# A change to a kernel

A Trainium2 kernel in Tile. Each change is traced through the code before it is run; then its result is given, and at the end why.

## The inputs

From the reference program:

~~~python
D_MODEL = 2048
BATCH = 1
SEQ = 512
DEPTH = 1
CONV_WIDTH = D_MODEL // 2
CONV_K = 3
HEAD_DIM = 128
ATTN_WIDTH = D_MODEL // 2
N_HEADS = ATTN_WIDTH // HEAD_DIM
D_FF = 4 * D_MODEL
BLOCK_Q = 128
EPS = 1e-6
SPLIT_SIZES = (CONV_WIDTH, CONV_WIDTH, CONV_WIDTH,
               ATTN_WIDTH, ATTN_WIDTH, ATTN_WIDTH,
               N_HEADS, D_MODEL, D_MODEL)
IN_COLS = sum(SPLIT_SIZES)
SPLIT_POINTS = tuple(int(v) for v in np.cumsum(SPLIT_SIZES)[:-1])
kernel_name = "hybrid_conv_fox_gated_block"
_drawn_inputs = setup_inputs
def setup_inputs(seed: int = 0) -> dict:
    key = jax.random.key(seed)
    ks = jax.random.split(key, 14)
    nrm = jax.random.normal
    x = nrm(ks[0], (BATCH, SEQ, D_MODEL), jnp.float32)
    g_mix = 1.0 + 0.02 * nrm(ks[1], (DEPTH, D_MODEL), jnp.float32)
    w_in = nrm(ks[2], (DEPTH, D_MODEL, IN_COLS), jnp.float32) * D_MODEL ** -0.5
    b_f = 2.0 + 0.5 * nrm(ks[3], (DEPTH, N_HEADS), jnp.float32)
    b_gate = 0.02 * nrm(ks[4], (DEPTH, 2 * D_MODEL), jnp.float32)
    conv_w = nrm(ks[5], (DEPTH, CONV_K, CONV_WIDTH), jnp.float32) * CONV_K ** -0.5
    w_conv_out = nrm(ks[6], (DEPTH, CONV_WIDTH, D_MODEL), jnp.float32) * CONV_WIDTH ** -0.5
    w_attn_out = nrm(ks[7], (DEPTH, ATTN_WIDTH, D_MODEL), jnp.float32) * ATTN_WIDTH ** -0.5
    w_mix_out = nrm(ks[8], (DEPTH, D_MODEL, D_MODEL), jnp.float32) * D_MODEL ** -0.5
    g_mlp = 1.0 + 0.02 * nrm(ks[9], (DEPTH, D_MODEL), jnp.float32)
    w_ff1 = nrm(ks[10], (DEPTH, D_MODEL, D_FF), jnp.float32) * D_MODEL ** -0.5
    w_ff2 = nrm(ks[11], (DEPTH, D_FF, D_MODEL), jnp.float32) * D_FF ** -0.5
    g_final = 1.0 + 0.02 * nrm(ks[12], (D_MODEL,), jnp.float32)
    return {"x": x, "g_mix": g_mix, "w_in": w_in, "b_f": b_f, "b_gate": b_gate,
            "conv_w": conv_w, "w_conv_out": w_conv_out, "w_attn_out": w_attn_out,
            "w_mix_out": w_mix_out, "g_mlp": g_mlp, "w_ff1": w_ff1, "w_ff2": w_ff2,
            "g_final": g_final}
def setup_inputs(seed=0):
    import zlib
    import numpy as np
    out = dict(_drawn_inputs(seed))
    spreads = {}
    factors = {'g_mix': 2.867, 'b_gate': 8.0, 'g_mlp': 11.716, 'g_final': 8.474}
    for name, (base, spread) in spreads.items():
        noise = np.random.default_rng([zlib.crc32(name.encode()), seed]).standard_normal(out[name].shape)
        drawn = base * np.exp(spread * noise) if base else spread * noise
        out[name] = __import__('jax').numpy.asarray(drawn.astype(out[name].dtype))
    for name, factor in factors.items():
        out[name] = (out[name] * factor).astype(out[name].dtype)
    return out
~~~

## The kernel

This version passes the check below. Parts that the changes do not touch are left out, as marked.

~~~python
from contextlib import ExitStack
import concourse.bass as bass
import concourse.tile as tile
from concourse import mybir
from concourse._compat import with_exitstack
from concourse.masks import make_identity
F32 = mybir.dt.float32
F32R = mybir.dt.float32r
BF16 = mybir.dt.bfloat16
AF = mybir.ActivationFunctionType
ALU = mybir.AluOpType
AX = mybir.AxisListType
P = 128
S = 512
D = 2048
KT = D // P
NT = S // P
HS = S // 2
CW = D // 2
CT = CW // P
AW = D // 2
NH = AW // P
DFF = 4 * D
EPS = 1e-6
NEG = -1.0e30
COL_K, COL_Q = 3 * CW + AW, 3 * CW
COL_AV = 3 * CW + 2 * AW
COL_F = COL_AV + AW
COL_GC = COL_F + NH
COL_GA = COL_GC + D
VW = AW // 4
V1W = (AW // 2 + NH) // 2
QSCALE = float(P) ** -0.5
WBUF, SHIFT, PAD = 33 * 64, 16, 16
ORDER = ("A11", "A12", "S4", "S2", "S3", "S1", "A22")
PLACE = {"A11": 0, "A12": 1, "S4": 2, "S2": 3, "S1": 4, "S3": 5, "A22": 6}
@with_exitstack
def tile_hybrid_block(ctx: ExitStack, tc, x, g_mix, w_in, b_f, b_gate, conv_w, w_conv_out,
# ... lines 39 to 43 left out
    const = ctx.enter_context(tc.tile_pool(name="const", bufs=1))
    stat = ctx.enter_context(tc.tile_pool(name="stat", bufs=2))
    main = ctx.enter_context(tc.tile_pool(name="main", bufs=1))
    pp = ExitStack()
    psum = pp.enter_context(tc.tile_pool(name="psum", bufs=1, space=bass.MemoryType.PSUM, reuse_waits="tile"))
    dram = ctx.enter_context(tc.tile_pool(name="dram", bufs=1, space=bass.MemoryType.DRAM))
    def phase(name):
        return tc.tile_pool(name=name, bufs=1, reuse_waits="tile")
    def bank(i, name):
        return psum.tile([P, S], F32, tag=f"p{i}", name=name)
    def pair(i, dt, name):
        return main.tile([P, 2, D], dt, tag=f"t{i}", name=name)
    def otile(shape, name, dt=F32):
        return main.tile(shape, dt, tag="o", name=name, bufs=5)
    v_d = dram.tile([NT, P, AW], F32, name="v_d")
    kq_d = dram.tile([2, NH, P, S], F32, name="kq_d")
    z_d = dram.tile([3, CT, P, S], F32, name="z_d")
    g_d = dram.tile([2, KT, P, S], F32, name="g_d")
    ys_d = dram.tile([P, 2, CT // 2, 7, HS], F32, name="ys_d")
    held_d = dram.tile([4, P, S], F32, name="held_d")
    a_d = dram.tile([CT, P, S], F32, name="a_d")
    x1_d = dram.tile([NT, P, D], F32, name="x1_d")
    s_d = [dram.tile([P, 2, 4, 7, HS], F32, name=f"s_d{i}") for i in range(DFF // 1024)]
    warm = const.tile([P, 1], F32, name="warm")
    nc.vector.memset(warm, 0.0)
    nc.scalar.activation(out=warm, in_=warm, func=AF.Square)
    ident = const.tile([P, P], F32, name="ident")
    make_identity(nc, ident)
    mhalf = const.tile([P, 1], F32, name="mhalf")
    nc.gpsimd.memset(mhalf, -0.5)
    NV = 4 * KT + 3 * CT
    cols = const.tile([P, NV], F32, name="cols")
    bf = const.tile([P, NH], F32, name="bf")
    fl = const.tile([P, NT, NH], F32, name="fl")
    gmixT, gmlpT = cols[:, 0:KT], cols[:, KT:2 * KT]
    bgT = cols[:, 2 * KT:4 * KT]
    cwT = cols[:, 4 * KT:]
    def split(src, hi, lo, one=1.0):
        nc.scalar.activation(out=hi, in_=src, func=AF.Copy, scale=one)
        nc.vector.tensor_tensor(out=lo, in0=src, in1=hi.bitcast(F32), op=ALU.subtract)
    def sub(out, a, b):
        nc.vector.tensor_tensor(out=out, in0=a, in1=b, op=ALU.subtract)
    def add(out, a, b):
        nc.vector.tensor_tensor(out=out, in0=a, in1=b, op=ALU.add)
    def parts(shape, at=0):
        q, w = shape[1:]
        return tuple(main.tile([P, WBUF], F32R, tag=tag, name=tag, bufs=2)[:, at:at + q * w]
                     .rearrange("p (q c) -> p q c", q=q) for tag in ("th", "tl"))
    otile([P, 2, V1W], "lay")
    for i in range(4):
        main.tile([P, KT // 2, V1W], F32, tag=f"x{i}", name="lay")
    main.tile([P, PAD], F32, tag="pad", name="lay")
# ... lines 96 to 98 left out
    for i in range(8):
        bank(i, "lay")
    def mm_cols(ps, Sx, hi, lo, first, extra=None):
        ps = ps[0].rearrange("p (j s) -> p j s", j=2)
        nq = hi.shape[1]
        for part in range(2):
            for q in range(nq):
# ... lines 106 to 111 left out
                for j in range(2):
                    o, js = ps[:, j, :], slice(j * P, (j + 1) * P)
                    if part == 0:
                        nc.tensor.matmul(o, hi[:, q, js], Sh, start=first and q == 0 and j == 0, stop=False,
                                         skip_group_check=True)
                        nc.tensor.matmul(o, hi[:, q, js], Sl, start=False, stop=False, skip_group_check=True)
                    else:
                        nc.tensor.matmul(o, lo[:, q, js], Sh, start=False, stop=q == nq - 1, skip_group_check=True)
    def mm_rows(ps, Sx, hi, lo, first, blocks=range(2)):
        nq, w = hi.shape[1], hi.shape[2]
        for b in blocks:
            o = ps[b][:, :w] if len(ps) == 2 else ps[0][:, b * w:(b + 1) * w]
            begin = first and (b == 0 or len(ps) == 2)
            ts = slice(b * P, (b + 1) * P)
            for part in range(2):
                for q in range(nq):
                    Sh, Sl = (e[:, ts] for e in Sx(q))
                    if part == 0:
                        nc.tensor.matmul(o, Sh, hi[:, q, :], start=begin and q == 0, stop=False, skip_group_check=True)
                        nc.tensor.matmul(o, Sl, hi[:, q, :], start=False, stop=False, skip_group_check=True)
                    else:
                        nc.tensor.matmul(o, Sh, lo[:, q, :], start=False, stop=q == nq - 1, skip_group_check=True)
    def moving(t):
        return lambda q: (t[:, 0, q, :], t[:, 1, q, :])
    free, later = [0, 1, 2, 3], []
    class Group:
        def __init__(self, view, c1, c2, w, ST, mm, banks, put, scale=1.0, extra={}):
            self.extra = extra
            self.view, self.cs, self.w, self.ST, self.mm, self.banks = view, (c1, c2), w, ST, mm, banks
            self.put, self.scale, self.at = put, scale, {}
            self.nq = view.shape[0] // (2 * P)
        def load(self, i, j):
            t = main.tile([P, self.nq, self.w], F32, tag=f"x{free[0]}", name=f"x{i}{j}")
            self.at[i, j] = free.pop(0)
            c = self.cs[j]
            src = self.view[:, c:c + self.w].rearrange("(q two p) c -> two p q c", two=2, p=P)
            nc.sync.dma_start(out=t, in_=src[i])
            return t
        def acc(self, which):
            return [bank(i, which) for i in self.banks["abcd".index(which)]]
        def run(self, ps, n, src, first):
            hi, lo = parts([P, self.nq, self.w], SHIFT if self.w == HS else 0)
            split(src, hi, lo)
            if n in self.extra:
                self.mm(ps, self.ST(n), hi, lo, first, self.extra[n])
            else:
                self.mm(ps, self.ST(n), hi, lo, first)
        def snap(self, ps, scale=1.0):
            s = otile([P, 2, self.w], "o")
            if len(ps) == 1:
                nc.scalar.activation(out=s, in_=ps[0][:, :2 * self.w].rearrange("p (b c) -> p b c", b=2), func=AF.Copy,
                                     scale=scale)
            else:
                for b in range(2):
                    nc.scalar.activation(out=s[:, b, :], in_=ps[b][:, :self.w], func=AF.Copy, scale=scale)
            return s
        def plus(self, s, ps, scale=1.0):
            if len(ps) == 1:
                pairs = [(s, ps[0][:, :2 * self.w].rearrange("p (b c) -> p b c", b=2))]
            else:
                pairs = [(s[:, b, :], ps[b][:, :self.w]) for b in range(2)]
            for o, p in pairs:
                if scale == 1.0:
                    add(o, p, o)
                else:
                    nc.vector.scalar_tensor_tensor(out=o, in0=p, scalar=scale, in1=o, op0=ALU.mult, op1=ALU.add)
        def done(self, *ij):
            free.append(self.at.pop(ij))
        def head(self, keep=False, between=lambda: None, order=((0, 0), (1, 0)), rows=lambda i: None):
            X = self.X = {}
# ... lines 182 to 190 left out
            self.plus(s1, b)
            if not keep:
                self.done(0, 0)
                self.done(1, 0)
            self.put(0, 0, s1)
        def quarters(self, *order):
            X = self.X if self.at else {}
            for ij in order:
                if ij not in self.at:
                    X[ij] = self.load(*ij)
            return X
        def tail(self):
            X = self.quarters((0, 1), (1, 1))
# ... lines 204 to 230 left out
        def tail2(self):
            X = self.quarters((0, 1), (0, 0), (1, 1), (1, 0))
# ... lines 233 to 260 left out
    def eights(t, w=S):
        return tuple(t[:, e].rearrange("p (k s) -> p k s", s=w) for e in range(2))
    def wchunk(view, k0, c0, slot):
        raw = main.tile([P, 4, S], F32, tag=f"x{slot}", name="raw")
        nc.sync.dma_start(out=raw, in_=view[k0 * P:(k0 + 4) * P, c0:c0 + S].rearrange("(q p) c -> p q c", p=P))
        hi, lo = parts([P, 4, S])
        split(raw, hi, lo)
        return hi, lo
    turns, cycle = [0], [0, 3, 2]
    def slot():
        turns[0] += 1
        return cycle[turns[0] % 3]
    def gemm_t(view, kt, c0, act, banks, consume):
        ps = [bank(i, "pt") for i in banks]
        for k0 in range(0, kt, 4):
            hi, lo = wchunk(view, k0, c0, slot())
            for j in range(4):
                js = slice(j * P, (j + 1) * P)
                for q in range(4):
                    k = k0 + q
                    xh, xl = act(k)
                    nc.tensor.matmul(ps[j], hi[:, q, js], xh, start=k == 0, stop=False)
                    nc.tensor.matmul(ps[j], hi[:, q, js], xl, start=False, stop=False)
                    nc.tensor.matmul(ps[j], lo[:, q, js], xh, start=False, stop=k == kt - 1)
        for j in range(4):
            consume(j, ps[j])
    def mm3(ps, xh, xl, hi, lo, first, last):
        nc.tensor.matmul(ps, xh, hi, start=first, stop=False)
        nc.tensor.matmul(ps, xh, lo, start=False, stop=False)
        nc.tensor.matmul(ps, xl, hi, start=False, stop=last)
    def gemm_n(view, kt, c0, act, banks, consume, toks=range(NT), between={}):
        ps = {t: bank(i, "pn") for t, i in zip(toks, banks)}
        for k0 in range(0, kt, 4):
            hi, lo = wchunk(view, k0, c0, slot())
            for t in toks:
                for q in range(4):
                    xh, xl = act(k0 + q, t)
                    mm3(ps[t], xh, xl, hi[:, q, :], lo[:, q, :], k0 + q == 0, k0 + q == kt - 1)
            between.get(k0 // 4, lambda: None)()
        for t in toks:
            consume(t, ps[t])
    def rstd_of(part, both=False):
        v = stat.tile([P, 1], F32, tag="v", name="v")
        nc.vector.tensor_reduce(out=v, in_=part, axis=AX.X, op=ALU.add)
        r = stat.tile([P, 1], F32, tag="r", name="r")
        nc.gpsimd.tensor_tensor(out=r, in0=v, in1=mhalf, op=ALU.pow)
        return (v, r) if both else r
    def square_part(src, part, junk):
        nc.scalar.activation(out=junk, in_=src, func=AF.Square, scale=D ** -0.5, accum_out=part)
    class Quarters:
        def __init__(self, ph, gT):
            self.gT = gT
            self.ST = {}
            for n in ("A11", "A12"):
                self.tiles(n)
            self.h1 = self.quad(pair(PLACE["S1"], F32, "h1"))
            self.h2 = self.quad(ph.tile([P, 2, D], F32, tag="h", name="h2"))
            self.H = {(0, 0): self.h1[:, 1], (1, 0): self.h1[:, 0], (0, 1): self.h2[:, 1], (1, 1): self.h2[:, 0]}
        def moving(self, n):
            return moving(self.ST[n])
        def quad(self, t):
            return t.rearrange("p e (q s) -> p e q s", q=KT // 2)
        def tiles(self, n):
            self.ST[n] = self.quad(pair(PLACE[n], F32R, n))
        def put(self, n, src, ts=slice(0, HS), one=1.0):
            split(src[:, :, ts], self.ST[n][:, 0, :, ts], self.ST[n][:, 1, :, ts], one)
        def turn(self, ts, cs, dgs, banks):
            n = S // (P * len(ts))
            out = []
            for c, i in zip(range(cs.start, cs.stop, n), banks):
                pt = bank(i, "ptr").rearrange("p (k s) -> p k s", k=n)
                for k in range(n):
                    for e, t in enumerate(ts):
                        nc.tensor.matmul(pt[:, k, e * P:(e + 1) * P], xin[t][:, (c + k) * P:(c + k + 1) * P], dgs[t],
                                         start=True, stop=True)
                out.append((c, pt))
            return out
        def gained(self, t, turned):
            i, ts = t // 2, slice(t % 2 * P, (t % 2 + 1) * P)
            for c, pt in turned:
                p2 = pt.rearrange("p (q two) b -> p two q b", two=2)
                g2 = self.gT[:, c:c + 4].rearrange("p (q two) -> p two q", two=2)
                for par in range(2):
                    nc.vector.tensor_tensor(out=self.H[i, par][:, c // 2:c // 2 + 2, ts], in0=p2[:, par],
                                            in1=g2[:, par].unsqueeze(2).to_broadcast([P, 2, P]), op=ALU.mult)
        def gained_both(self, i, turned):
            for c, pt in turned:
                for k in range(2):
                    o, g = self.H[i, k][:, c // 2, :], self.gT[:, c + k:c + k + 1]
                    if c % 4:
                        nc.vector.tensor_scalar(out=o, in0=pt[:, k, :], scalar1=g, scalar2=None, op0=ALU.mult)
                    else:
                        nc.scalar.activation(out=o, in_=pt[:, k, :], func=AF.Copy, scale=g)
        def sums(self):
            H = self.H
            add(H[1, 1], H[1, 0], H[1, 1])
            sub(H[1, 0], H[0, 0], H[1, 0])
            sub(H[0, 0], H[1, 1], H[0, 0])
            sub(H[0, 1], H[0, 1], H[0, 0])
            for n, h in (("S4", (0, 1)), ("S2", (0, 0)), ("S3", (1, 0)), ("S1", (1, 1))):
                self.tiles(n)
                self.put(n, H[h])
# ... lines 363 to 366 left out
    def load_rows(t, n, queues):
        w = D // n
        for i in range(n):
            queues[i % len(queues)].dma_start(out=xin[t][:, i * w:(i + 1) * w], in_=x[t * P:(t + 1) * P, i * w:(i + 1) * w])
    load_rows(0, 4, (nc.sync,))
    load_rows(1, 2, (nc.sync,))
    rows = main.tile([NV, P], F32, tag="x3", name="rows")
# ... lines 374 to 382 left out
    ss1 = const.tile([P, NT, 5], F32, name="ss1")
# ... lines 384 to 387 left out
    dgs = {t: main.tile([P, WBUF], F32, tag="th", name="dg", bufs=2)[:, :P] for t in (1, 0)}
    dgs.update((t, dg2[:, t % 2 * P:(t % 2 + 1) * P]) for t in (2, 3))
    def squares(t, n):
        w = D // n
        for i in range(n):
            square_part(xin[t][:, i * w:(i + 1) * w], ss1[:, t, i:i + 1], junk[:, i * w:(i + 1) * w])
    def factors_of(ts):
        n = len(ts)
        v, r = (stat.tile([P, 2], F32, tag=f"{k}2", name=k) for k in "vr")
        t = slice(ts[0], ts[0] + n)
        nc.gpsimd.tensor_tensor(out=v[:, :n], in0=ss1[:, t, 0], in1=ss1[:, t, 4], op=ALU.add)
        nc.gpsimd.tensor_tensor(out=r[:, :n], in0=v[:, :n], in1=mhalf.to_broadcast([P, n]), op=ALU.pow)
        for k, t in enumerate(ts):
            nc.scalar.activation(out=dgs[t], in_=ident, func=AF.Copy, scale=r[:, k:k + 1])
    nc.vector.memset(ss1[:, 2:4, 0:1], 1.0)
    squares(0, 4)
    nc.vector.tensor_scalar(out=dgs[0], in0=ident, scalar1=rstd_of(ss1[:, 0, :]), scalar2=None, op0=ALU.mult)
    Q1.gained(0, Q1.turn((0,), range(0, KT), dgs, (0, 1, 2, 5)))
    Q1.put("A11", Q1.H[0, 0], slice(0, P))
# ... lines 407 to 412 left out
    def store_v(c0, w):
        def put(i, j, v):
            c = c0 + j * w
            n = min(w, AW - c)
            nc.gpsimd.dma_start(out=v_d[2 * i:2 * i + 2, :, c:c + n].rearrange("t p c -> p t c"), in_=v[:, :, :n])
            if n < w:
                add(fl[:, 2 * i:2 * i + 2, :], v[:, :, n:], bf.unsqueeze(1).to_broadcast([P, 2, NH]))
        return put
    def store_kq(hp):
        def put(i, j, v):
            nc.gpsimd.dma_start(out=kq_d[j, 2 * hp:2 * hp + 2, :, i * HS:(i + 1) * HS].rearrange("b p c -> p b c"), in_=v)
        return put
# ... lines 425 to 427 left out
    def kq(hp, banks):
        return Group(w_in, COL_K + hp * HS, COL_Q + hp * HS, HS, Q1.moving, mm_cols, banks, store_kq(hp), QSCALE,
                     extra={"S3": "first"})
    def steady(n):
        return ((2 + n % 2,), (3 - n % 2,), (0,), (1,))
    def whole(g):
        g.head(True)
        g.tail2()
# ... lines 436 to 453 left out
    def at(name, shape=None, dt=F32):
        return pb.tile(shape or [P, S], dt, tag="at", name=name, bufs=6)
    fa = const.tile([P, NT, NH], F32, name="fa")
# ... lines 457 to 459 left out
    lf = const.tile([P, NT, NH], F32, name="lf")
    nc.vector.tensor_scalar(out=lf, in0=fl, scalar1=0.0, scalar2=None, op0=ALU.min)
    nc.vector.tensor_tensor(out=lf, in0=lf, in1=fa, op=ALU.subtract)
    ut = at("ut")
# ... lines 464 to 466 left out
    pc = bank(4, "pc")
    for t in range(NT):
        nc.tensor.matmul(pc[:NH, t * P:], lf[:, t, :], ut[:, :S - t * P], start=(t == 0), stop=(t == NT - 1))
    ncT = at("ncT", [NH, S])
    nc.vector.tensor_scalar(out=ncT, in0=pc[:NH, :], scalar1=-1.0, scalar2=None, op0=ALU.mult)
    pcn = bank(5, "pcn")
    for t in range(NT):
        nc.tensor.transpose(pcn[:, t * NH:(t + 1) * NH], ncT[:, t * P:(t + 1) * P], ident[:NH, :NH])
    cn = const.tile([P, NT, NH], F32, name="cn")
    nc.vector.tensor_scalar(out=cn.rearrange("p t h -> p (t h)"), in0=pcn[:, :NT * NH], scalar1=-1.0, scalar2=None,
                            op0=ALU.mult)
    identb = const.tile([P, P], BF16, name="identb")
    nc.vector.tensor_copy(identb, ident)
    maskb = const.tile([P, P], BF16, name="maskb")
# ... lines 481 to 483 left out
    cparts = pb.tile([96, S], BF16, name="cparts")
    nc.gpsimd.memset(cparts, 0.0)
    c1 = at("c1", [NH, S])
    nc.vector.tensor_copy(cparts[0:NH, :], ncT)
    nc.vector.tensor_tensor(out=c1, in0=ncT, in1=cparts[0:NH, :], op=ALU.subtract)
    nc.vector.tensor_copy(cparts[32:32 + NH, :], c1)
    c1b = at("c1b", [NH, S], BF16)
    nc.vector.tensor_copy(c1b, c1)
    c2 = at("c2", [NH, S])
    nc.vector.tensor_tensor(out=c2, in0=c1, in1=c1b, op=ALU.subtract)
    nc.vector.tensor_copy(cparts[64:64 + NH, :], c2)
    sel = pb.tile([96, NH, P], BF16, name="sel")
    nc.gpsimd.memset(sel, 0.0)
    nc.vector.memset(warm, 1.0)
    for b in range(3):
        nc.scalar.activation(out=sel[32 * b:32 * b + NH, :, :], in_=identb[0:NH, 0:NH].unsqueeze(2).to_broadcast([NH, NH, P]),
                             func=AF.Copy, scale=warm[0:NH, :])
    mt = [0]
    def m1(name):
        mt[0] += 1
        return bank(4 + mt[0] % 4, name)
    def attend(h):
        kT, qT = at("kT"), at("qT")
        nc.sync.dma_start(out=kT, in_=kq_d[0, h])
        nc.sync.dma_start(out=qT, in_=kq_d[1, h])
        vv = at("vv", [P, NT, P])
        nc.sync.dma_start(out=vv, in_=v_d[:, :, h * P:(h + 1) * P].rearrange("t p c -> p t c"))
        o = bank(4, "o")
        for qi in range(NT):
            n = (qi + 1) * P
            qs = slice(qi * P, n)
            sc = bank(5 + 2 * (qi % 2), "sc")
            nc.tensor.matmul(sc[:, :n], qT[:, qs], kT[:, :n], start=True, stop=False)
            nc.tensor.matmul(sc[:, :n], sel[:, h, :], cparts[:, :n], start=False, stop=False)
            nc.tensor.matmul(sc[:, qs], identb, maskb, start=False, stop=True)
            nm = stat.tile([P, 1], F32, tag="nm", name="nm")
            nc.vector.tensor_reduce(out=nm, in_=sc[:, :n], axis=AX.X, op=ALU.max, negate=True)
            bias = stat.tile([P, 1], F32, tag="bias", name="bias")
            nc.vector.scalar_tensor_tensor(out=bias, in0=nm, scalar=cn[:, qi, h:h + 1], in1=cn[:, qi, h:h + 1],
                                           op0=ALU.subtract, op1=ALU.add)
            p = at("p")
            sm = stat.tile([P, 1], F32, tag="sm", name="sm")
            nc.scalar.activation(out=p[:, :n], in_=sc[:, :n], func=AF.Exp, bias=bias, accum_out=sm)
            rs = stat.tile([P, 1], F32, tag="rs", name="rs")
            nc.vector.reciprocal(out=rs, in_=sm)
            nc.vector.tensor_scalar(out=p[:, :n], in0=p[:, :n], scalar1=rs, scalar2=None, op0=ALU.mult)
            tp = bank(6, "tp")
            for ki in range(qi + 1):
                nc.tensor.transpose(tp[:, ki * P:(ki + 1) * P], p[:, ki * P:(ki + 1) * P], ident)
            pt = at("pt")
            nc.vector.tensor_copy(pt[:, :n], tp[:, :n])
            for ki in range(qi + 1):
                nc.tensor.matmul(o[:, qs], vv[:, ki, :], pt[:, ki * P:(ki + 1) * P], start=(ki == 0), stop=(ki == qi))
        ov = at("ov")
        nc.scalar.activation(out=ov, in_=o, func=AF.Copy)
        nc.gpsimd.dma_start(out=a_d[h], in_=ov)
    begin = [const.tile([P, 1], F32, name=f"begin{q}") for q in range(CT // 2)]
    for b in begin:
        nc.vector.memset(b, 1.0)
    def conv_load(q):
        tiles = []
        for e in range(2):
            t = {n: pq.tile([P, S], F32, tag=f"{n}{e}", name=n) for n in ("cb", "cc", "cv")}
            for k, n in enumerate(("cb", "cc", "cv")):
                nc.gpsimd.dma_start(out=t[n], in_=z_d[k, 2 * q + e])
            t["u"] = pq.tile([P, S + 2], F32, tag=f"u{e}", name="u")
            tiles.append(t)
        return tiles
    def conv_sums(q, tiles):
        nc.vector.memset(begin[q], 1.0)
        for e, t in enumerate(tiles):
            f, u, y = 2 * q + e, t["u"], t["cv"]
            nc.gpsimd.memset(u[:, 0:2], 0.0)
            nc.vector.scalar_tensor_tensor(out=u[:, 2:], in0=t["cv"], scalar=begin[q], in1=t["cc"], op0=ALU.mult,
                                           op1=ALU.mult)
            w = [cwT[:, i * CT + f:i * CT + f + 1] for i in range(3)]
            nc.vector.tensor_scalar(out=y, in0=u[:, 0:S], scalar1=w[0], scalar2=None, op0=ALU.mult)
            for i in (1, 2):
                nc.vector.scalar_tensor_tensor(out=y, in0=u[:, i:S + i], scalar=w[i], in1=y, op0=ALU.mult, op1=ALU.add)
            nc.vector.tensor_tensor(out=y, in0=t["cb"], in1=y, op=ALU.mult)
        even, odd, s13, s24 = tiles[0]["cv"], tiles[1]["cv"], tiles[0]["cc"], tiles[0]["cb"]
        a11, a21, a12, a22 = even[:, :HS], even[:, HS:], odd[:, :HS], odd[:, HS:]
        add(s13[:, :HS], a21, a22)
        sub(s13[:, HS:], a11, a21)
        sub(s24[:, :HS], s13[:, :HS], a11)
        sub(s24[:, HS:], a12, s24[:, :HS])
        for t, h, n, w in ((even, tiles[0]["u"], 0, HS), (odd, tiles[1]["u"], 1, S), (s13, tiles[1]["cc"], 3, S),
                           (s24, tiles[1]["cb"], 5, S)):
            split(t[:, :w], h[:, :w].bitcast(F32R), t[:, :w])
            for e, o in enumerate((h, t)):
                nc.gpsimd.dma_start(out=ys_d[:, e, q, n:n + w // HS], in_=o[:, :w].rearrange("p (n s) -> p n s", s=HS))
    def apart(i, name="S4", row=4):
        spare = bank(i, "spare")
        def extra(q, Sh, h):
            if q == row:
                nc.tensor.matmul(spare[:, :192], h[:, :P], Sh[:, :192], start=True, stop=True)
        return {name: extra}
    n = 0
    for g in (4, 2, 0, 5, 3, 1):
        def put_z(i, j, v, g=g):
            f = 4 * (g % 2) + 2 * j
            nc.gpsimd.dma_start(out=z_d[g // 2, f:f + 2, :, i * HS:(i + 1) * HS].rearrange("b p c -> p b c"), in_=v)
        if n < NH // 2:
            for h in (2 * n, 2 * n + 1):
                attend(h)
        whole(Group(w_in, g * S, g * S + HS, HS, Q1.moving, mm_cols, steady(n), put_z,
                    extra={} if n < NH // 2 else {"A11": "first", **apart(4, "S2", 0)}))
        n += 1
    ph.close()
    ph = ExitStack()
    pq = ph.enter_context(phase("pq"))
    for f in range(0, KT, 2):
        q = f // 4 if f % 4 == 0 else None
        if q is not None:
            tiles = conv_load(q)
        def put_g(i, j, v, f=f, q=q):
            one = 1.0 if q is None or (i, j) != (1, 1) else begin[q]
            for b in range(2):
                k = j * KT + f + b
                nc.scalar.activation(out=v[:, b, :], in_=v[:, b, :], func=AF.Sigmoid, bias=bgT[:, k:k + 1], scale=one)
            nc.gpsimd.dma_start(out=g_d[j, f:f + 2, :, i * HS:(i + 1) * HS].rearrange("b p c -> p b c"), in_=v)
        whole(Group(w_in, COL_GC + f * P, COL_GA + f * P, HS, Q1.moving, mm_cols, steady(n), put_g,
                    extra=apart(4, "S2", 0)))
        if q is not None:
            conv_sums(q, tiles)
        n += 1
    YS = {}
    def load_y(t, names, at):
        for e in range(2):
            nc.gpsimd.dma_start(out=t[:, e].bitcast(F32), in_=ys_d[:, e, :, at:at + len(names)])
        for e, n in enumerate(names):
            YS[n] = moving(t[:, :, :, e])
    for place, names, first in ((0, ("A11", "A12"), 0), (1, ("S1", "S3"), 3), (5, ("S2", "S4"), 5)):
        load_y(main.tile([P, 2, CT // 2, 2, HS], F32R, tag=f"t{place}", name="ys"), names, first)
    ph.close()
    ph = ExitStack()
    pc_ = ph.enter_context(phase("pc"))
    load_y(pc_.tile([P, 2, CT // 2, 1, HS], F32R, tag="y22", name="ys"), ("A22",), 2)
    cycle[:], turns[0] = [i for i in free if i != 1], 2
    def attention():
        r = []
        for i, place in enumerate((cycle[2], 1)):
            raw = main.tile([P, 4, S], F32, tag=f"x{place}", name="araw")
            nc.sync.dma_start(out=raw, in_=a_d[4 * i:4 * i + 4].rearrange("k p s -> p k s"))
            hi, lo = eights(pair((3, 2)[i], F32R, "act"))
            split(raw, hi, lo)
            r.append((hi, lo))
        return lambda k: tuple(e[:, k % 4, :] for e in r[k // 4])
    class Columns(Group):
        def load(self, i, j):
            if (1 - i, j) not in self.at:
                self.at[i, j] = main.tile([P, 2, self.nq, self.w], F32, tag=f"x{slot()}", name=f"y{j}")
            else:
                self.at[i, j] = self.at[1 - i, j]
            t, c = self.at[i, j][:, i], self.cs[j]
            src = self.view[:, c:c + self.w].rearrange("(q two p) c -> two p q c", two=2, p=P)
            nc.sync.dma_start(out=t, in_=src[i])
            return t
        def done(self, *ij):
            self.at.pop(ij)
    M, held = {}, {}
    def conv_out(c, banks):
        gates = {}
        for i, j in ((0, 0), (1, 1), (0, 1), (1, 0)):
            gates[i, j] = pc_.tile([P, 2, HS], F32, tag="hg", name="gates", bufs=4)
            k = 4 * c + 2 * j
            nc.gpsimd.dma_start(out=gates[i, j], in_=g_d[0, k:k + 2, :, i * HS:(i + 1) * HS].rearrange("k p s -> p k s"))
        if c < 3:
            held[c] = main.tile([P, 4, S], F32, tag="x1", name="held")
        def put(i, j, v):
            ts = slice(i * HS, (i + 1) * HS)
            o = held[c][:, 2 * j:2 * j + 2, ts] if c < 3 else v
            nc.vector.tensor_tensor(out=o, in0=v, in1=gates[i, j], op=ALU.mult)
            if c == 3:
                nc.gpsimd.dma_start(out=held_d[2 * j:2 * j + 2, :, ts].rearrange("k p s -> p k s"), in_=o)
        whole(Columns(w_conv_out, c * S, c * S + HS, HS, YS.get, mm_cols, tuple((b,) for b in banks), put,
                      extra={"A11": "first", "S3": "first"}))
    def attn_out(c, banks):
        if c == 3:
            held[c] = main.tile([P, 4, S], F32, tag="x1", name="held")
            nc.sync.dma_start(out=held[c], in_=held_d.rearrange("k p s -> p k s"))
        def cons_at(j, ps, held=held[c], c=c):
            g = otile([P, S], "gt")
            nc.sync.dma_start(out=g, in_=g_d[1, 4 * c + j])
            nc.vector.tensor_tensor(out=g, in0=ps, in1=g, op=ALU.mult)
            add(g, g, held[:, j, :])
            k = 4 * c + j
            for p in range(2):
                hi, lo = M[p, k // 8]
                split(g[:, p * HS:(p + 1) * HS], hi[:, k % 8, :], lo[:, k % 8, :])
        gemm_t(w_attn_out, CT, c * S, aact, banks, cons_at)
    lower, upper = range(4), range(4, 8)
    aact = attention()
    turns[0] = 2
    M[0, 0], M[1, 0] = (eights(pair(i, F32R, "m"), HS) for i in (4, 6))
    for c in (0, 1):
        conv_out(c, lower)
        attn_out(c, upper)
    conv_out(2, lower)
    conv_out(3, upper)
    M[0, 1] = eights(pair(5, F32R, "m"), HS)
    ph.close()
    ph = ExitStack()
    pc_ = ph.enter_context(phase("pm"))
    M[1, 1] = eights(pc_.tile([P, 2, D], F32R, tag="h", name="m"), HS)
    attn_out(2, lower)
    attn_out(3, upper)
    ss2 = const.tile([P, NT, 5], F32, name="ss2")
    nc.vector.memset(ss2[:, :, 4:5], EPS)
    def rows_block(*at):
        t = main.tile([P, 2, 2, S], F32, tag="x1", name="x1")
        for e, (i, c) in enumerate(at):
            nc.gpsimd.dma_start(out=t[:, e], in_=x[i * HS:(i + 1) * HS, c * S:(c + 1) * S].rearrange(
                "(t p) c -> p t c", p=P))
            X1[i, c] = t[:, e]
    def mact(k, t):
        hi, lo = M[t // 2, k // 8]
        ts = slice(t % 2 * P, (t % 2 + 1) * P)
        return hi[:, k % 8, ts], lo[:, k % 8, ts]
    def add_into(c):
        def f(t, ps):
            xs = X1[t // 2, c][:, t % 2, :]
            add(xs, ps, xs)
            square_part(xs, ss2[:, t, c:c + 1], ps)
            if t % 2:
                i = t // 2
                nc.gpsimd.dma_start(out=x1_d[2 * i:2 * i + 2, :, c * S:(c + 1) * S].rearrange("t p c -> p t c"),
                                    in_=X1[i, c])
        return f
    class Blocks:
        def __init__(self):
            self.T, self.at, self.F = {}, {}, {}
            for c in (0, 1):
                self.piece(2 * c, [(n, c) for n in ("A11", "A12", "A22", "S1")])
                self.piece(2 * c + 1, [("S2", c), ("S4", c), ("S3", c), ("A22", c + 2)])
        def piece(self, k, names):
            t = main.tile([P, 4, 2, 2, HS], F32R, tag=f"t{k}", name="ST")
            self.T[k] = t
            for e, name in enumerate(names):
                self.at[name] = (k, e)
        def moving(self, n):
            def f(q):
                k, e = self.at[n, q // 2]
                return self.T[k][:, e, 0, q % 2, :], self.T[k][:, e, 1, q % 2, :]
            return f
        def put(self, name, c, src):
            k, e = self.at[name, c]
            split(src, self.T[k][:, e, 0], self.T[k][:, e, 1])
        def turn(self, i, c, banks=(6, 7)):
            self.F[i, c] = [bank(b, "ptr").rearrange("p (two s) -> p two s", two=2) for b in banks]
            for q, pt in enumerate(self.F[i, c]):
                for par in range(2):
                    k = 2 * q + par
                    for t in range(2):
                        nc.tensor.transpose(pt[:, par, t * P:(t + 1) * P], X1[i, c][:, t, k * P:(k + 1) * P], ident)
        def gained(self, i, c):
            up, down = otile([P, 2, HS], "up"), otile([P, 2, HS], "down")
            for q, pt in enumerate(self.F[i, c]):
                for par, o in enumerate((up, down)):
                    k = 4 * c + 2 * q + par
                    nc.scalar.activation(out=o[:, q, :], in_=pt[:, par, :], func=AF.Copy, scale=gmlpT[:, k:k + 1])
            self.F[i, c] = up, down
        def split_banks(self, c):
            for par, name in enumerate(("A11", "A12")):
                k, e = self.at[name, c]
                for q, pt in enumerate(self.F[0, c]):
                    hi, lo = (self.T[k][:, e, h, q, :] for h in range(2))
                    g = gmlpT[:, 4 * c + 2 * q + par:4 * c + 2 * q + par + 1]
                    nc.scalar.activation(out=hi, in_=pt[:, par, :], func=AF.Copy, scale=g)
                    nc.vector.scalar_tensor_tensor(out=lo, in0=pt[:, par, :], scalar=g, in1=hi.bitcast(F32), op0=ALU.mult,
                                                   op1=ALU.subtract)
        def split_first(self, c):
            self.put("A11", c, self.F[0, c][0])
            self.put("A12", c, self.F[0, c][1])
        def sums(self, c):
            (a11, a12), (a21, a22) = self.F[0, c], self.F[1, c]
            self.put("A22", c, a22)
            add(a22, a21, a22)
            self.put("S1", c, a22)
            sub(a21, a11, a21)
            self.put("S3", c, a21)
            sub(a11, a22, a11)
            self.put("S2", c, a11)
            sub(a12, a12, a11)
            self.put("S4", c, a12)
    X1 = {}
    rows_block((0, 0), (1, 0))
    gemm_n(w_mix_out, KT, 0, mact, range(4), add_into(0))
    rows_block((0, 1), (1, 1))
    Q2 = Blocks()
    def first(c):
        Q2.turn(0, c)
        Q2.gained(0, c)
        Q2.split_first(c)
    def second(c):
        Q2.turn(1, c)
        Q2.gained(1, c)
    gemm_n(w_mix_out, KT, S, mact, (4, 5, 0, 1), add_into(1), between={0: lambda: first(0), 1: lambda: second(0),
                                                                       2: lambda: Q2.sums(0)})
    rows_block((0, 2), (0, 3))
    gemm_n(w_mix_out, KT, 2 * S, mact, (2, 3), add_into(2), (0, 1),
           between={0: lambda: first(1), 1: lambda: second(1), 2: lambda: Q2.sums(1)})
    def first2():
        Q2.turn(0, 2)
        Q2.gained(0, 2)
    gemm_n(w_mix_out, KT, 3 * S, mact, (4, 5), add_into(3), (0, 1), between={0: first2})
    Q2.piece(4, [("A11", 2), ("A12", 2), ("A11", 3), ("A12", 3)])
    Q2.piece(5, [(n, 2) for n in ("S2", "S4", "S3", "S1")])
    def first3():
        Q2.turn(0, 3, (4, 5))
        rows_block((1, 2), (1, 3))
    gemm_n(w_mix_out, KT, 2 * S, mact, (0, 1), add_into(2), (2, 3),
           between={0: first3, 1: lambda: Q2.split_first(2), 2: lambda: Q2.split_banks(3)})
    def sums2():
        Q2.sums(2)
        Q2.gained(0, 3)
    gemm_n(w_mix_out, KT, 3 * S, mact, (2, 3), add_into(3), (2, 3), between={0: lambda: second(2), 1: sums2})
    Q2.piece(6, [(n, 3) for n in ("S2", "S4", "S3", "S1")])
    def factors(common, r):
        ms = const.tile([P, NT], F32, name="ms")
        nc.vector.tensor_reduce(out=ms, in_=ss2, axis=AX.X, op=ALU.add)
        nc.gpsimd.tensor_tensor(out=r, in0=ms, in1=mhalf.to_broadcast([P, NT]), op=ALU.pow)
        ones = const.tile([P, P], F32, name="ones")
# ... lines 807 to 809 left out
        mean, back = (const.tile([P, 1], F32, name=n) for n in ("mean", "back"))
        nc.vector.tensor_reduce(out=mean, in_=pt[:, :NT], axis=AX.X, op=ALU.add)
        nc.gpsimd.tensor_tensor(out=common, in0=mean, in1=mhalf, op=ALU.pow)
        nc.vector.reciprocal(out=back, in_=common)
        nc.vector.tensor_scalar(out=r, in0=r, scalar1=back, scalar2=None, op0=ALU.mult)
        nc.vector.tensor_tensor(out=r, in0=r, in1=r, op=ALU.mult)
    held = []
    def put_u(g):
        quarters = {}
        def square(v, out):
            nc.scalar.activation(out=out, in_=v, func=AF.Square)
        def sums(j):
            r = pf.tile([P, 7, HS], F32, tag="r", name="r")
            if j == 0:
                nc.scalar.activation(out=r[:, 0:2], in_=held.pop(0), func=AF.Copy)
            else:
                square(quarters[0, j], r[:, 0:2])
            low = quarters[1, j]
# ... lines 828 to 833 left out
            h = pf.tile([P, 7, HS], F32R, tag="rh", name="rh")
# ... lines 835 to 839 left out
        def hold():
            c = pf.tile([P, 2, HS], F32, tag="c", name="c")
            square(quarters[0, 0], c)
            held.append(c)
        def put(i, j, v):
            nc.scalar.activation(out=v, in_=v, func=AF.Relu, scale=common)
            quarters[i, j] = v
            if (i, j) == (0, 0):
                later.append(hold)
            elif j == 0:
                later.append(lambda: sums(0))
            elif (0, 1) in quarters and (1, 1) in quarters:
                sums(1)
        return put
    def ff1(g, banks):
        return Group(w_ff1, g * S, g * S + HS, HS, Q2.moving, mm_cols, banks, put_u(g),
                     extra={"A12": "first", "S3": "first"} if g == 0 else apart(0, "S2", 0))
    ph.close()
    ph = ExitStack()
    pf = ph.enter_context(phase("pf"))
    n = turns[0] + 1
    free[:] = [cycle[(n + i) % 3] for i in range(3)] + [1]
    common, turned = const.tile([P, 1], F32, name="common"), const.tile([P, NT], F32, name="turned")
    def rest():
        second(3)
        factors(common, turned)
# ... lines 866 to 869 left out
    US = ((4, ("A11", "A12")), (5, ("S2", "S3")), (6, ("S1", "A22")), (2, ("S4",)))
    def load_sums(seg, ks, ST):
        for k in ks:
            place, names = US[k]
            t = main.tile([P, 2, 4, len(names), HS], F32R, tag=f"t{place}", name="us")
            for e in range(2):
                nc.gpsimd.dma_start(out=t[:, e].bitcast(F32), in_=s_d[seg][:, e, :, 2 * k:2 * k + len(names)])
            for e, n in enumerate(names):
                ST[n] = moving(t[:, :, :, e])
    for g in range(1, DFF // S):
        group = ff1(g, ((2 + 2 * (g % 2),), (3,), (1 if g < DFF // S - 1 else 2,), (7,)))
        group.head(True, order=((0, 0), (0, 1), (1, 0)))
        if g == DFF // S - 1:
# ... lines 883 to 891 left out
    pairs = ph.enter_context(tc.tile_pool(name="pairs", bufs=1, space=bass.MemoryType.PSUM, reuse_waits="tile"))
    xp = [pair(i, F32, "x1") for i in (0, 1)]
    x1 = [xp[t // 2][:, t % 2] for t in range(NT)]
    ss3 = const.tile([P, NT, 5], F32, name="ss3")
    nc.vector.memset(ss3[:, :, 4:5], EPS)
    NSEG, NW = DFF // 1024, 1024
    in_rows = set()
    def place(i, j, cg, e):
        t, c = 2 * i + e, 2 * cg + j
        return t, c, x1[t][:, c * S:(c + 1) * S]
    def onto_rows(i, j, cg, ps, e, r=None):
        t, c, xs = place(i, j, cg, e)
        nc.vector.scalar_tensor_tensor(out=xs, in0=ps[e], scalar=turned[:, t:t + 1] if r is None else r, in1=xs,
                                       op0=ALU.mult, op1=ALU.add)
    def finish(i, j, cg, ps, e):
        onto_rows(i, j, cg, ps, e)
        t, c, xs = place(i, j, cg, e)
        square_part(xs, ss3[:, t, c:c + 1], otile([P, S], "junk"))
    def gain(t, one):
        xs = x1[t][:, :2 * S]
        nc.vector.scalar_tensor_tensor(out=xs, in0=xs, scalar=one, in1=gf[:, :2 * S], op0=ALU.mult, op1=ALU.mult)
    class Final:
        def __init__(self, t):
            self.t, self.x = t, x1[t]
            self.v, self.r = rstd_of(ss3[:, t, :], both=True)
        def columns(self, c, q):
            cs = slice(c * S, (c + 1) * S)
            if c < 2:
                nc.scalar.activation(out=self.x[:, cs], in_=self.x[:, cs], func=AF.Copy, scale=self.r)
            else:
                nc.vector.scalar_tensor_tensor(out=self.x[:, cs], in0=self.x[:, cs], scalar=self.r, in1=gf[:, cs],
                                               op0=ALU.mult, op1=ALU.mult)
            q.dma_start(out=out[self.t * P:(self.t + 1) * P, cs], in_=self.x[:, cs])
        def all(self):
            self.columns(0, nc.sync)
            self.columns(3, nc.sync)
            self.columns(1, nc.scalar)
            self.columns(2, nc.sync)
    def residual(i, j, cg):
        c = 2 * cg + j
        old = pg.tile([P, 2, S], F32, tag="old", name="old", bufs=2)
        nc.gpsimd.dma_start(out=old, in_=x1_d[2 * i:2 * i + 2, :, c * S:(c + 1) * S].rearrange("t p c -> p t c"))
        for e in range(2):
            t, _, xs = place(i, j, cg, e)
            nc.vector.scalar_tensor_tensor(out=xs, in0=xs, scalar=turned[:, t:t + 1], in1=old[:, e], op0=ALU.mult,
                                           op1=ALU.add)
        in_rows.add((i, j, cg))
    def banks2(i, name):
        return tuple(pairs.tile([P, S], F32, tag=f"q{i}{e}", name=name) for e in range(2))
    def unit(seg, cg, ST):
# ... lines 942 to 945 left out
        X, at = {}, {}
        end = seg == NSEG - 1 and cg == 1
        for i, j in ((0, 1), (1, 1), (0, 0), (1, 0)) if end else ((0, 0), (1, 0), (0, 1), (1, 1)):
            at[i, j] = free.pop(0)
            t = main.tile([P, 4, S], F32, tag=f"x{at[i, j]}", name=f"y{i}{j}")
# ... lines 951 to 954 left out
        def run(ps, n, src, first):
            hi, lo = parts([P, 4, S])
            split(src, hi, lo)
            mm_rows(ps, ST[n], hi, lo, first)
        last = seg == NSEG - 1
        begun = set()
        def into(i, j, ps, end=False):
            for e in range(2):
                xs = place(i, j, cg, e)[2]
                if last and end:
                    finish(i, j, cg, ps, e)
                elif seg == 0 and (i, j) not in begun:
                    nc.scalar.activation(out=xs, in_=ps[e], func=AF.Copy)
                elif (i, j, cg) in in_rows:
                    onto_rows(i, j, cg, ps, e)
                else:
                    add(xs, ps[e], xs)
            begun.add((i, j))
        t2 = main.tile([P, 4, S], F32, tag="t3", name="t2")
        if end:
            one = const.tile([P, 1], F32, name="one")
            nc.vector.tensor_copy(one, turned[:, 0:1])
            sub(t2, X[1, 1], X[0, 1])
            run(a, "A11", X[0, 0], True)
            onto_rows(0, 0, cg, a, 1)
            onto_rows(0, 0, cg, a, 0, one)
            nc.vector.memset(one, 1.0)
            run(d, "S3", t2, True)
            sub(X[0, 0], X[0, 1], X[0, 0])
# ... lines 984 to 988 left out
            for t in (2, 3):
                gain(t, one)
            run(d, "A22", X[0, 1], False)
            into(1, 0, d, True)
            run(a, "S1", X[0, 0], False)
            into(1, 1, a, True)
            p4 = (main.tile([P, 4, S], F32R, tag="t3", name="th4"),
                  main.tile([P, 4, S], F32R, tag=f"x{at[0, 1]}", name="tl4"))
            split(X[1, 1], *p4)
            for t in (2, 3):
                Final(t).all()
            p2 = parts([P, 4, S])
            split(X[1, 0], *p2)
            for t in (0, 1):
                gain(t, one)
            for e in range(2):
                mm_rows(b, ST["A12"], *p2, False, (e,))
# ... lines 1006 to 1036 left out
    for seg in range(NSEG):
        ST = us0
        if seg > 0:
            ST = {}
            load_sums(seg, range(4), ST)
        if seg == 1:
            gf = pg.tile([P, D], F32, tag="h", name="gf")
# ... lines 1044 to 1047 left out
_INS = ['x', 'g_mix', 'w_in', 'b_f', 'b_gate', 'conv_w', 'w_conv_out', 'w_attn_out', 'w_mix_out', 'g_mlp',
        'w_ff1', 'w_ff2', 'g_final']
_OUTS = [((1, 512, 2048), 'float32')]
def kernel(**inputs):
# ... lines 1052 to 1058 left out
    for name in _INS:
        a = _np.ascontiguousarray(inputs[name])
        arrays[f"in_{name}_dram"] = a
        args.append(nc.dram_tensor(f"in_{name}_dram", a.shape, _mybir.dt.from_np(a.dtype), kind="ExternalInput").ap())
    for i, (shape, dtype) in enumerate(_OUTS):
        dt = _mybir.dt.from_np(_np.dtype(dtype))
        args.append(nc.dram_tensor(f"out_{i}_dram", shape, dt, kind="ExternalOutput").ap())
# ... lines 1066 to 1071 left out
~~~

## The check

Each version is built for the chip and then run in the instruction-level simulator with its race detector on. The run must end, and the outputs must be finite and agree with the reference within bounds. A version can fail by a data race, a semaphore race, a deadlock, NaN or inf, wrong values, a read of memory that it has not written, or a refusal by the build. The simulator fills memory that was never written with NaN and refuses most reads of bytes that still belong to an earlier tile. Tile gives a tile its slot at its first write; tiles of one tag take their slots in the order in which the code first writes them, while other ready work may be reordered; a deadlock over slots is found when the kernel is built. The race detector takes semaphore waits and drains, with what follows from them, as order. Queue order serves between TensorE's matmuls and transposes, except in the row-tile case below; on another engine it does not order a compute instruction's write after an earlier compute instruction's read, whatever the distance. It also counts as data races, when nothing orders them, two engines on one PSUM bank and 32-partition quadrant, reads included; two matmuls from different row tiles of one tiling mode into one bank and quadrant; and two Pool instructions in which different Q7 cores both read or both write the same 16 partitions, the cores being counted from each operand's start partition. A wait on an engine's compute instruction covers its earlier compute instructions. Most reads of SBUF or PSUM bytes last written under another tensor's name are refused, padding included.

## Change 1, to the kernel above

~~~diff
--- before.py
+++ after.py
@@ -597,7 +597,7 @@
         if q is not None:
             tiles = conv_load(q)
         def put_g(i, j, v, f=f, q=q):
-            one = 1.0 if q is None or (i, j) != (1, 1) else begin[q]
+            one = 1.0 if q is None or (i, j) != ((1, 1) if q < 3 else (0, 0)) else begin[q]
             for b in range(2):
                 k = j * KT + f + b
                 nc.scalar.activation(out=v[:, b, :], in_=v[:, b, :], func=AF.Sigmoid, bias=bgT[:, k:k + 1], scale=one)
@@ -626,7 +626,7 @@
             raw = main.tile([P, 4, S], F32, tag=f"x{place}", name="araw")
             nc.sync.dma_start(out=raw, in_=a_d[4 * i:4 * i + 4].rearrange("k p s -> p k s"))
             hi, lo = eights(pair((3, 2)[i], F32R, "act"))
-            split(raw, hi, lo)
+            split(raw, hi, lo, lag)
             r.append((hi, lo))
         return lambda k: tuple(e[:, k % 4, :] for e in r[k // 4])
     class Columns(Group):
@@ -642,6 +642,8 @@
         def done(self, *ij):
             self.at.pop(ij)
     M, held = {}, {}
+    lag = const.tile([P, 1], F32, name="lag")
+    nc.vector.memset(lag, 1.0)
     def conv_out(c, banks):
         gates = {}
         for i, j in ((0, 0), (1, 1), (0, 1), (1, 0)):
@@ -653,7 +655,10 @@
         def put(i, j, v):
             ts = slice(i * HS, (i + 1) * HS)
             o = held[c][:, 2 * j:2 * j + 2, ts] if c < 3 else v
-            nc.vector.tensor_tensor(out=o, in0=v, in1=gates[i, j], op=ALU.mult)
+            if (c, i, j) == (0, 0, 0):
+                nc.vector.scalar_tensor_tensor(out=o, in0=v, scalar=lag, in1=gates[i, j], op0=ALU.mult, op1=ALU.mult)
+            else:
+                nc.vector.tensor_tensor(out=o, in0=v, in1=gates[i, j], op=ALU.mult)
             if c == 3:
                 nc.gpsimd.dma_start(out=held_d[2 * j:2 * j + 2, :, ts].rearrange("k p s -> p k s"), in_=o)
         whole(Columns(w_conv_out, c * S, c * S + HS, HS, YS.get, mm_cols, tuple((b,) for b in banks), put,
@@ -673,11 +678,12 @@
                 split(g[:, p * HS:(p + 1) * HS], hi[:, k % 8, :], lo[:, k % 8, :])
         gemm_t(w_attn_out, CT, c * S, aact, banks, cons_at)
     lower, upper = range(4), range(4, 8)
-    aact = attention()
-    turns[0] = 2
     M[0, 0], M[1, 0] = (eights(pair(i, F32R, "m"), HS) for i in (4, 6))
     for c in (0, 1):
         conv_out(c, lower)
+        if c == 0:
+            nc.vector.memset(lag, 1.0)
+            aact = attention()
         attn_out(c, upper)
     conv_out(2, lower)
     conv_out(3, upper)
~~~

### Trace

1. Hunks in order.
 - `put_g`: for q = 3 the `begin[q]` scale moves from block (1,1) to (0,0). It touches `begin[3]`, [P,1] F32 in SBUF.
 - `attention`: `split(raw, hi, lo, lag)` gives the Copy activation a [P,1] scale. It touches tags x{cycle[2]}, x1, t3 and t2.
 - New `lag`, [P,1] F32 in `const`, with a memset of 1.0.
 - `conv_out.put`: at (c,i,j) = (0,0,0) the product becomes a `scalar_tensor_tensor` with `lag`. It touches `held[0]` and `gates[0,0]`.
 - The calls: `aact = attention()` and `turns[0] = 2` leave their place before `M`. `attention()` now stands between `conv_out(0)` and `attn_out(0)`, after a second memset of `lag`.

2. `begin[3]`. Who writes it before each read? `nc.vector.memset(b, 1.0)` runs over all four when they are made. At f = 12, q = 3, so `(i, j) != ((1, 1) if q < 3 else (0, 0))` picks `begin[3]` for `put(0, 0, s1)`, which the end of `head` calls. `conv_sums(3, tiles)` then writes it again with `nc.vector.memset(begin[q], 1.0)` and reads it on Vector. That memset is a write after the ScalarE activation's read, which Tile tracks and orders. For q = 0, 1, 2 the choice is still (1,1). The value is always 1.0, so only the start of the conv for q = 3 moves earlier. Its inputs come from `conv_load(q)` before the group, so nothing it needs lies behind it in a cycle. This hunk is sound.

3. `lag` operands. The activation takes `scale=one` as a [P,1] F32 SBUF column; the Trainium skill (ScalarE: Activation LUTs) allows immediates or per-partition pointer operands there. In `put`, `scalar_tensor_tensor` has `in0=v` (the snapped tile) and `in1=gates[i, j]`, both F32 in SBUF, a start partition of 0 for each, and the F32 scalar `lag`. The arithmetic is (v·1.0)·gate, the old product. Both are legal.

4. `lag` bytes. The first memset stands after `class Columns` and before any call of `conv_out`, so the (0,0,0) product reads written bytes. The second memset must wait for that read, and the splits in `attention` read after the second memset. So the splits are tied behind the first block of `conv_out(0)`. Does that block need `aact`? `conv_out` uses `YS.get`, `g_d` and `w_conv_out` only. No cycle arises from `lag` alone.

5. Slot counter. The line `cycle[:], turns[0] = [i for i in free if i != 1], 2` already sets 2, and `attention` uses `cycle[2]` directly without calling `slot()`. The removed `turns[0] = 2` therefore changed nothing. In `conv_out(0)` `Columns.load` makes a new tile once per j as long as its partner is in `self.at`. The first two slot calls give turns 3 and 4, that is `cycle[0]` and `cycle[1]`; parts of `head` and `tail2` are left out, so whether there are further calls is not settled. `x{cycle[2]}` for the first `araw` is then not held by `conv_out(0)` on the two-call count. `attn_out(0)` next takes turn 5, `cycle[2]`, after that `araw` is read by its split, which needs no matmul of `attn_out`.

6. Tags t3 and t2. `pair((3, 2)[i], F32R, "act")` is first written later than before. `YS` holds t0, t1 and t5, and `M` holds t4 and t6, so nothing new takes t3 or t2 in between. The old holders are the Q1 tiles S2 and S4's kin, whose last readers precede. These close.

7. Tag x1. For i = 1 `attention` makes `main.tile([P, 4, S], F32, tag=f"x{place}", name="araw")` with place 1, so tag x1, in `main` with `bufs=1`. Who else holds x1 at that point? `conv_out(0)` ran `if c < 3: held[c] = main.tile([P, 4, S], F32, tag="x1", name="held")`, and its puts write `held[0]` through `o = held[c][:, 2 * j:2 * j + 2, ts]`. In the old order `araw` was written and split first, and `held[0]` followed it. In the new order `held[0]` is first written first, and `araw` is second in line for the one slot.

8. When is `held[0]` free? Its readers are in `attn_out(0)`: `cons_at` has the default `held=held[c]` and does `add(g, g, held[:, j, :])` for j = 0 to 3. That follows `g = ps * g`, with `ps` the finished bank from `gemm_t(w_attn_out, CT, c * S, aact, banks, cons_at)`. So the slot is released only after all four of these reads.

9. What do those reads need? `gemm_t` has kt = 8, so k0 is 0 and 4. For k0 = 0 `act(k)` returns `r[0]`, from the first `araw` in x{cycle[2]}; these matmuls can run. For k0 = 4, k = 4 to 7 gives `r[k // 4] = r[1]`, the pair in t2. That pair is written by `split(raw, hi, lo, lag)` from the second `araw`, the tile in x1. Only after k = 7 (`stop=k == kt - 1`) does `consume(j, ps[j])` read the bank.

10. The ring is thus: the DMA into the second `araw` needs x1; x1 needs the `cons_at` adds on `held[0]`; the adds need the banks; the banks need the k = 4 to 7 matmuls; those need t2; t2 needs the split of the second `araw`; that needs the DMA. Could a different order open it? First writes on one tag keep code order, so `araw` cannot take x1 ahead of `held[0]`. Could a finer release than the whole tile open it? Both tiles are [P, 4, S], the DMA fills the slot, and even the j = 0 read needs k = 7. The ring closes on every schedule.

11. Remaining places. `attn_out(1)` reuses the same `aact`, and later `held` tiles on x1 come after. PSUM use (for c = 0 and 1, banks 0–3 for `conv_out`, 4–7 for `attn_out`) is unchanged. `lag` adds 4 bytes of payload plus padding per partition, so growth is small.

12. Forecast: the values, operands and `lag` order all hold. The move of `attention()` behind `held[0]` makes two tiles of the single-slot tag x1 wait on each other, certain on every schedule, and the builder's slot assignment should report it as a deadlock before any simulation.

Verdict before the run: it deadlocks (chance of passing: 3 in 100).

### Result

The version deadlocked.

~~~text
DeadlockException: Deadlock detected!
Tile araw_9680 (needed by I-9681, InstDMACopy from kernel.py::627) is waiting for a slot of tag 'x1' of pool 'main' (bufs=1); all of that tag's slots are held by held_9444.
Tile gates_10211 (needed by I-10212, InstDMACopy from kernel.py::652) is waiting for a slot of tag 'hg' of pool 'pc' (bufs=4); all of that tag's slots are held by gates_9829, gates_9831, gates_9833, gates_9835.
Tile raw_10125 (needed by I-10126, InstDMACopy from kernel.py::265) is waiting for a slot of tag 'x2' of pool 'main' (bufs=1); all of that tag's slots are held by y0_9838.
Tile y1_10286 (needed by I-10287, InstDMACopy from kernel.py::640) is waiting for a slot of tag 'x3' of pool 'main' (bufs=1); all of that tag's slots are held by raw_10071.
Tile o_9969 (needed by I-9970, InstActivation from kernel.py::162) is waiting for a slot of tag 'o' (without tag= or offset=, a tile's tag is its name) of pool 'main' (bufs=5); all of that tag's slots are held by gt_9797, gt_9805, gt_9813, gt_9821, o_9871.
Tile th_10037 (needed by I-10039, InstActivation from kernel.py::82) is waiting for a slot of tag 'th' (without tag= or offset=, a tile's tag is its name) of pool 'main' (bufs=2); all of that tag's slots are held by th_10005, th_9745.
Tile y1_10524 (needed by I-10525, InstDMACopy from kernel.py::640) is waiting for a slot of tag 'x0' of pool 'main' (bufs=1); all of that tag's slots are held by y0_10220.
If the tiles on a line above must be live at the same time, raise bufs= for their tag or give some of them another tag.
  line 1072, in kernel: with _tile.TileContext(nc) as tc:
~~~

## Trying a fix

Step 10 found this fault: `araw_9680` is the second `araw`, and `held_9444` is `held[0]`, holding the only slot of tag `x1`. The other lines likely queue behind it. The second `araw` needs a slot independent of `held[0]`; `x{cycle[2]}` frees after the first split.

~~~diff
--- before.py
+++ after.py
@@ -623,5 +623,5 @@
     def attention():
         r = []
-        for i, place in enumerate((cycle[2], 1)):
+        for i, place in enumerate((cycle[2], cycle[2])):
             raw = main.tile([P, 4, S], F32, tag=f"x{place}", name="araw")
             nc.sync.dma_start(out=raw, in_=a_d[4 * i:4 * i + 4].rearrange("k p s -> p k s"))
~~~

Both `araw` tiles now take `x{cycle[2]}` in turn, before the first `raw` of `attn_out(0)`. Each needs only its DMA and split, and the splits depend on `lag` and `conv_out(0)`, never on `held[0]` being released, so the ring opens. Tile sizes, tags and totals stay unchanged. The two-call slot count of `conv_out(0)` fits the names in the message. The remaining risk is a left-out line or a hidden ring in another tag, which looks small. Chance of passing: 90 in 100.

The patched version passed the check.

The run confirms that the x1 ring is open and that no second fault lay behind it; the patched version was not run on a chip. It cures the fault and keeps every hunk. It gives up a possible overlap: the second `araw` load now waits for the first split. The forecast's "tags and totals stay unchanged" is false for tags: the second `araw` moves from x1 to `x{cycle[2]}`. No hunk was tested alone.

## Why change 1 failed

The deciding rule comes from the check's text and the message: tiles of one tag are first written in code order, and x1 has one slot. In the passing kernel `aact = attention()` stood first, so the second `araw` could be split and released before `held[0]` was written.

On a chip. The build stops while the instructions are being ordered, so no program exists and nothing reaches a chip.

The trace in hindsight. Steps 7 to 10 decided it, and they hold.

Step 5 rested on a count of two slot calls in `conv_out(0)`, with parts of `head` and `tail2` left out. The message fits two calls per `conv_out`: counting on from turn 2, turns 7 and 10 share one slot (`y0_9838`, `raw_10125` on x2), turns 9 and 12 another (`raw_10071`, `y1_10286` on x3), and turns 11 and 14 the third (`y0_10220`, `y1_10524` on x0). So `cycle[2]` is 0, the slot that the patched version uses for both `araw` tiles. Step 6's last readers of t3 and t2 rested on left-out code; the message names neither tag, and the patched version passed with those tags as the change left them.

To carry over. When a call that fills a single-slot tag is moved past code that fills the same tag, check whether the tile now first in line can be released without anything computed from the tile now second.
